# Row-sum kernel: a wider lead group of rows summed on ScalarE, with the last block's row split and the lead store's wait adjusted to match

A Trainium2 kernel in Tile, reviewed for correctness before it was run.

## The reference

~~~python
import numpy as np
def setup_inputs():
    batch, seq, dim = 32, 512, 1024
    return {
        "x": np.random.randn(batch, seq, dim).astype(np.float32),
        "multiplier": 0.5,
    }
def reference(x: np.ndarray, multiplier: float) -> np.ndarray:
    return (np.sum(x, axis=-1) * multiplier).astype(np.float32)
import numpy as _np_drawn
_drawn = setup_inputs
def setup_inputs():
    _np_drawn.random.seed(59236596)
    return _drawn()
~~~

## The kernel before

This version passed the check below.

~~~python
from contextlib import ExitStack
import concourse.bass as bass
import concourse.tile as tile
from concourse import mybir
from concourse._compat import with_exitstack
@with_exitstack
def kernel_body(
    ctx: ExitStack,
    tc: tile.TileContext,
    x: bass.AP,
    multiplier: float,
    out: bass.AP,
):
    nc = tc.nc
    tc.close()
    tc.compile()
    nc.switch_body("work")
    P = nc.NUM_PARTITIONS
    fp32 = mybir.dt.float32
    ADD = mybir.AluOpType.add
    x_flat = x.flatten_outer_dims()
    N, D = x_flat.shape
    rows = N // P
    out_flat = out.rearrange("b s -> (b s)")
    mul = float(multiplier)
    B = 16
    n_blocks = rows // B
    assert N == P * rows and rows == n_blocks * B
    own = rows - B
    tail = B - 1
    lead0 = P * (own + tail)
    x_rows = x_flat[0 : P * own, :].rearrange("(p c) d -> p c d", p=P)
    x_last = x_flat[P * own : lead0, :].rearrange("(p c) d -> p c d", p=P)
    x_lead = x_flat[lead0:N, :].rearrange("(p c) d -> p c d", p=P)
    out_rows = out_flat[0 : P * own].rearrange("(p c) -> p c", p=P)
    out_last = out_flat[P * own : lead0].rearrange("(p c) -> p c", p=P)
    out_lead = out_flat[lead0:N].rearrange("(p c) -> p c", p=P)
    def sbuf(name, *shape):
        return ctx.enter_context(nc.sbuf_tensor(name, list(shape), fp32)).ap()
    bufs = 3
    buf = [sbuf(f"xb{i}", P, B, D) for i in range(bufs)]
    sums = sbuf("sums", P, rows)
    res = sbuf("res", P, rows)
    cut = 608
    at = 640
    end = sbuf("end", P, at + D - cut)
    lead = sbuf("lead", P, 1, D)
    lead_res = sbuf("lead_res", P, 1)
    def sem(name):
        return nc.alloc_semaphore(name=name)
    dve_done = sem("dve_done")
    act_done = sem("act_done")
    counts = {"dve": 0, "act": 0}
    def marks(i, engine):
        s = dve_done if engine == "dve" else act_done
        i.then_inc(s, 1)
        counts[engine] += 1
        return counts[engine]
    def load(name, dst, src, free=None):
        landed = sem(name)
        i = nc.sync.dma_start(out=dst, in_=src)
        if free is not None:
            i.wait_op(dve_done, free, "sem-ge")
        i.then_inc(landed, 16)
        return landed
    def act_row(t, r, col):
        return nc.scalar.activation(
            out=t[:, r, :],
            in_=t[:, r, :],
            func=mybir.ActivationFunctionType.Copy,
            scale=mul,
            accum_out=res[:, col : col + 1],
        )
    def dve_sum(row, dst, scale):
        mid = row.shape[-1] // 2
        return nc.vector.tensor_tensor_reduce(
            out=row[:, 0:mid],
            in0=row[:, 0:mid],
            in1=row[:, mid:],
            scale=scale,
            scalar=0.0,
            op0=ADD,
            op1=ADD,
            accum_out=dst,
        )
    marks(nc.vector.memset(end[:, at - 2 : at], 0.0), "dve")
    freed = []
    lead_landed = load("lead_landed", lead, x_lead)
    for b in range(n_blocks - 1):
        c0 = b * B
        t = buf[b % bufs]
        landed = load(
            f"landed{b}",
            t,
            x_rows[:, c0 : c0 + B, :],
            freed[b - bufs] if b >= bufs else None,
        )
        h = B if b < n_blocks - 2 else B // 2
        if b == 0:
            nc.vector.wait_ge(lead_landed, 16)
            marks(dve_sum(lead[:, 0, :], lead_res, mul), "dve")
        nc.vector.wait_ge(landed, 16)
        done = marks(
            nc.vector.reduce_sum(
                out=sums[:, c0 : c0 + h], in_=t[:, 0:h, :], axis=mybir.AxisListType.X
            ),
            "dve",
        )
        freed.append(done)
        scaled = nc.vector.tensor_single_scalar(
            out=res[:, c0 : c0 + h],
            in_=sums[:, c0 : c0 + h],
            scalar=mul,
            op=mybir.AluOpType.mult,
        )
        scaled.wait_op(dve_done, done, "sem-ge")
        early_dve = marks(scaled, "dve")
        if h < B:
            nc.scalar.wait_ge(landed, 16)
            for r in range(h, B):
                i = act_row(t, r, c0 + r)
            early_act = marks(i, "act")
    c0 = (n_blocks - 1) * B
    t = buf[(n_blocks - 1) % bufs]
    nc.sync.wait_ge(dve_done, freed[n_blocks - 1 - bufs])
    pieces = [(0, 7), (7, 12), (12, 14)]
    landed = [
        load(f"landed_p{k}", t[:, lo:hi, :], x_last[:, lo:hi, :])
        for k, (lo, hi) in enumerate(pieces)
    ]
    landed_end = [
        load(f"landed_e{k}", end[:, to : to + hi - lo], x_last[:, tail - 1, lo:hi])
        for k, (to, lo, hi) in enumerate(((0, 0, cut), (at, cut, D)))
    ]
    nc.sync.wait_ge(dve_done, early_dve)
    early = nc.sync.dma_start(out=out_rows, in_=res[:, 0:own])
    early.wait_op(act_done, early_act, "sem-ge")
    early_stored = sem("early_stored")
    early.then_inc(early_stored, 16)
    lead_store = nc.sync.dma_start(out=out_lead, in_=lead_res)
    lead_stored = sem("lead_stored")
    lead_store.then_inc(lead_stored, 16)
    on_act = {4, 5, 6, 10, 11, 13}
    for k, (lo, hi) in enumerate(pieces):
        on = [r for r in range(lo, hi) if r in on_act]
        nc.scalar.wait_ge(landed[k], 16)
        for r in on:
            i = act_row(t, r, c0 + r)
        late_act = marks(i, "act") if k == len(pieces) - 1 else None
        on = [r for r in range(lo, hi) if r not in on_act]
        nc.vector.wait_ge(landed[k], 16)
        for r in on:
            dve_sum(t[:, r, :], res[:, c0 + r : c0 + r + 1], mul)
    nc.vector.wait_ge(landed_end[0], 16)
    first = dve_sum(end[:, 0:cut], end[:, at - 1 : at], 1.0)
    first.then_inc(landed_end[1], 1)
    final = dve_sum(end[:, at - 2 :], res[:, rows - 2 : rows - 1], mul)
    final.wait_op(landed_end[1], 17, "sem-ge")
    done = marks(final, "dve")
    nc.sync.wait_ge(act_done, late_act)
    store = nc.sync.dma_start(out=out_last, in_=res[:, own : own + tail])
    store.wait_op(dve_done, done, "sem-ge")
    stored = sem("stored")
    store.then_inc(stored, 16)
    nc.sync.wait_ge(early_stored, 16)
    nc.sync.wait_ge(lead_stored, 16)
    nc.sync.wait_ge(stored, 16)
    def start_loads_at_entry(nc_):
        entry, *rest = nc_.main_func.blocks
        is_sp = lambda i: i.engine == mybir.EngineType.SP
        is_load = lambda i: type(i).__name__ == "InstDMACopy"
        for block in rest:
            body = list(block.instructions)
            own = [i for i in body if is_sp(i)]
            if not any(is_load(i) for i in own):
                continue
            lead = []
            for i in own:
                if not is_load(i) or i.sync_info.on_wait:
                    break
                lead.append(i)
            names = {i.name for i in lead}
            block.instructions = [i for i in body if i.name not in names]
            head = list(entry.instructions)
            at = next(
                k for k, i in enumerate(head) if is_sp(i) and type(i).__name__ == "InstDrain"
            )
            entry.instructions = head[:at] + lead + head[at:]
            return
    nc.at_finalize(start_loads_at_entry)
_INS = ['x', 'multiplier']
_OUTS = [((32, 512), 'float32')]
_NUMBERS = {'multiplier': 0.5}
def kernel(**inputs):
    import numpy as _np
    import concourse.bacc as _bacc
    import concourse.tile as _tile
    from concourse import mybir as _mybir
    from concourse.bass_utils import run_bass_kernel_spmd as _run
    nc = _bacc.Bacc("TRN2", target_bir_lowering=False, num_devices=1)
    arrays, args = {}, []
    for name in _INS:
        if name in _NUMBERS:
            args.append(_NUMBERS[name])
            continue
        a = _np.ascontiguousarray(inputs[name])
        if a.dtype.kind in "iu":
            a = a.astype(_np.int64)
        arrays[f"in_{name}_dram"] = a
        args.append(nc.dram_tensor(f"in_{name}_dram", a.shape, _mybir.dt.from_np(a.dtype), kind="ExternalInput").ap())
    for i, (shape, dtype) in enumerate(_OUTS):
        dt = _mybir.dt.from_np(_np.dtype(dtype))
        args.append(nc.dram_tensor(f"out_{i}_dram", shape, dt, kind="ExternalOutput").ap())
    with _tile.TileContext(nc) as tc:
        kernel_body(tc, *args)
    r = _run(nc, [arrays], core_ids=[0])
    got = tuple(r.results[0][f"out_{i}_dram"] for i in range(len(_OUTS)))
    return got[0]
~~~

## The change

The kernel sums each row of a 16384 by 1024 fp32 matrix and scales it by 0.5, streaming blocks of 16 rows per partition through three buffers. This version enlarges the group loaded first from one row per partition to four (`L = 4`) and gives it to ScalarE, which is otherwise idle early on, so VectorE can begin on block 0 at once. The last block shrinks to twelve rows, in pieces of 5, 4 and 2 plus one split row. That leaves less work after the final load lands.

~~~diff
--- before.py
+++ after.py
@@ -26,9 +26,10 @@
     B = 16
     n_blocks = rows // B
     assert N == P * rows and rows == n_blocks * B
     own = rows - B
-    tail = B - 1
+    L = 4
+    tail = B - L
     lead0 = P * (own + tail)
     x_rows = x_flat[0 : P * own, :].rearrange("(p c) d -> p c d", p=P)
     x_last = x_flat[P * own : lead0, :].rearrange("(p c) d -> p c d", p=P)
     x_lead = x_flat[lead0:N, :].rearrange("(p c) d -> p c d", p=P)
@@ -43,10 +44,10 @@
     res = sbuf("res", P, rows)
     cut = 608
     at = 640
     end = sbuf("end", P, at + D - cut)
-    lead = sbuf("lead", P, 1, D)
-    lead_res = sbuf("lead_res", P, 1)
+    lead = sbuf("lead", P, L, D)
+    lead_res = sbuf("lead_res", P, L)
     def sem(name):
         return nc.alloc_semaphore(name=name)
     dve_done = sem("dve_done")
     act_done = sem("act_done")
@@ -62,15 +63,15 @@
         if free is not None:
             i.wait_op(dve_done, free, "sem-ge")
         i.then_inc(landed, 16)
         return landed
-    def act_row(t, r, col):
+    def act_row(t, r, dst):
         return nc.scalar.activation(
             out=t[:, r, :],
             in_=t[:, r, :],
             func=mybir.ActivationFunctionType.Copy,
             scale=mul,
-            accum_out=res[:, col : col + 1],
+            accum_out=dst,
         )
     def dve_sum(row, dst, scale):
         mid = row.shape[-1] // 2
         return nc.vector.tensor_tensor_reduce(
@@ -96,10 +97,12 @@
             freed[b - bufs] if b >= bufs else None,
         )
         h = B if b < n_blocks - 2 else B // 2
         if b == 0:
-            nc.vector.wait_ge(lead_landed, 16)
-            marks(dve_sum(lead[:, 0, :], lead_res, mul), "dve")
+            nc.scalar.wait_ge(lead_landed, 16)
+            for r in range(L):
+                i = act_row(lead, r, lead_res[:, r : r + 1])
+            lead_act = marks(i, "act")
         nc.vector.wait_ge(landed, 16)
         done = marks(
             nc.vector.reduce_sum(
                 out=sums[:, c0 : c0 + h], in_=t[:, 0:h, :], axis=mybir.AxisListType.X
@@ -117,14 +120,14 @@
         early_dve = marks(scaled, "dve")
         if h < B:
             nc.scalar.wait_ge(landed, 16)
             for r in range(h, B):
-                i = act_row(t, r, c0 + r)
+                i = act_row(t, r, res[:, c0 + r : c0 + r + 1])
             early_act = marks(i, "act")
     c0 = (n_blocks - 1) * B
     t = buf[(n_blocks - 1) % bufs]
     nc.sync.wait_ge(dve_done, freed[n_blocks - 1 - bufs])
-    pieces = [(0, 7), (7, 12), (12, 14)]
+    pieces = [(0, 5), (5, 9), (9, 11)]
     landed = [
         load(f"landed_p{k}", t[:, lo:hi, :], x_last[:, lo:hi, :])
         for k, (lo, hi) in enumerate(pieces)
     ]
@@ -137,25 +140,26 @@
     early.wait_op(act_done, early_act, "sem-ge")
     early_stored = sem("early_stored")
     early.then_inc(early_stored, 16)
     lead_store = nc.sync.dma_start(out=out_lead, in_=lead_res)
+    lead_store.wait_op(act_done, lead_act, "sem-ge")
     lead_stored = sem("lead_stored")
     lead_store.then_inc(lead_stored, 16)
-    on_act = {4, 5, 6, 10, 11, 13}
+    on_act = {3, 4, 7, 8, 10}
     for k, (lo, hi) in enumerate(pieces):
         on = [r for r in range(lo, hi) if r in on_act]
         nc.scalar.wait_ge(landed[k], 16)
         for r in on:
-            i = act_row(t, r, c0 + r)
+            i = act_row(t, r, res[:, c0 + r : c0 + r + 1])
         late_act = marks(i, "act") if k == len(pieces) - 1 else None
         on = [r for r in range(lo, hi) if r not in on_act]
         nc.vector.wait_ge(landed[k], 16)
         for r in on:
             dve_sum(t[:, r, :], res[:, c0 + r : c0 + r + 1], mul)
     nc.vector.wait_ge(landed_end[0], 16)
     first = dve_sum(end[:, 0:cut], end[:, at - 1 : at], 1.0)
     first.then_inc(landed_end[1], 1)
-    final = dve_sum(end[:, at - 2 :], res[:, rows - 2 : rows - 1], mul)
+    final = dve_sum(end[:, at - 2 :], res[:, own + tail - 1 : own + tail], mul)
     final.wait_op(landed_end[1], 17, "sem-ge")
     done = marks(final, "dve")
     nc.sync.wait_ge(act_done, late_act)
     store = nc.sync.dma_start(out=out_last, in_=res[:, own : own + tail])
~~~

## The check

The check is the build for the chip, then a run in the instruction-level simulator with its race detector on. The run must end, and the outputs must be finite and agree with the reference within bounds. The ways it can end:

A. it passes
B. a data race: two accesses to the same memory (SBUF, PSUM or DRAM) that nothing orders, a PSUM bank conflict among them
C. a semaphore race: a wait that different increments can meet, or an increment or clear that is not ordered with a wait and can change what the wait sees
D. deadlock or hang: instructions wait on each other for ever, whether the build finds the cycle, the simulator stops, or the run times out
E. NaN or inf turns up in an output or on the way
F. wrong values: finite, but they differ from the reference by more than the check allows
G. a read of memory that was never written or still holds another tile's data, or an access out of bounds
H. the build refuses the kernel: no space, an operand or instruction that the hardware rules do not allow, or a check of the builder such as low-precision accumulation
I. the chip stops the program with an error

## The review, before the run

**Sizes.** N = 16384, so `rows` = 128, `n_blocks` = 8, `own` = 112, `tail` = 12 and `lead0` = 15872. `x_lead` has 512 rows, four per partition, which matches `lead` [P, 4, D] and `lead_res` [P, 4].

**SBUF space.** This is the place that deserves the least trust. Every tensor is entered on `ctx` and stays live to the end, so the sizes add up. Per partition:
- `buf`: 3 × 16 × 1024 × 4 = 196608 bytes.
- `sums` and `res`: 512 each, 1024 together.
- `end`: (640 + 1024 − 608) × 4 = 4224.
- `lead`: 4 × 1024 × 4 = 16384, where it was 4096.
- `lead_res`: 16, where it was 4.

The total is 218256 bytes; the earlier version needed 205956. The Trainium skill's page "SBUF — State Buffer" gives 224 KiB active on trn2, less 16 KiB of DMA-descriptor scratch. That leaves about 208 KiB, or 212992 bytes.

The earlier version fitted with 7036 bytes to spare. The change adds 12300, so the new layout is 5264 bytes over. Padding can only make it worse. `lead` is allocated after the three buffers and `end`, when 201856 bytes are taken and 11136 remain for its 16384. `L = 2` would have fitted; `L = 4` does not.

The kernel issues no DMA from GpSimd, but nothing in it gives the scratch back: `Bacc("TRN2", ...)` is built with no such option. If the allocator offered the whole 229376 bytes, this would fit.

**act_done.** Lead is mark 1, block 6 is mark 2 and the last piece is mark 3. `early.wait_op(act_done, early_act, ...)` waits for 2, `lead_store.wait_op(act_done, lead_act, ...)` for 1, and the final SP wait for 3. All are reachable, and ScalarE meets the work in that order. Marking only the last ACTIVATE of a group is the pattern that already passed for block 6.

**dve_done.** Removing the lead mark shifts every later count by one. The counts are taken from `marks`, so `freed`, `early_dve` and `done` follow. The memset is mark 1, block 0's reduction is mark 2, and `scaled` waits for 2, so the memset stays ordered before later uses of `end`.

**Load semaphores.** Each load has its own and reaches 16. `landed_end[1]` gets 16 from the DMA and 1 from `first`, and `final` waits for 17. Unchanged and safe.

**Buffer reuse.** Block 7 uses `buf[1]`, last held by block 4, and SP waits for `freed[4]`. `lead` is loaded once and overwritten in place only by ScalarE after `nc.scalar.wait_ge(lead_landed, 16)`. Block 6's buffer is not reused.

**Hoisted loads.** The lead load and blocks 0 to 2 carry no wait and write separate tensors. Safe.

**Indices.** Pieces cover rows 0 to 10, and row 11 is the split row `tail - 1`. ScalarE takes 3, 4, 7, 8 and 10; VectorE takes 0, 1, 2, 5, 6 and 9. Each piece has at least one row on each engine. `final` writes column `own + tail - 1` = 123, and the last store reads 112 to 123, all written. Columns 124 to 127 of `res` are never written and never read.

**Stores.** The three output ranges are disjoint and cover all 16384 rows. The early store reads columns 0 to 111, ordered by `early_dve` and `early_act`.

**Numerics.** Moving rows to the ScalarE accumulator uses the same fp32 path that already passed. PSUM is not used.

Synchronisation and indexing hold up; the memory budget does not.

A 0.19, B 0.02, C 0.01, D 0.01, E 0.005, F 0.015, G 0.01, H 0.735, I 0.005

Forecast: H.

## The result

The version was refused by the build.

~~~text
AssertionError: ran out of SBUF while allocating tensor lead (dt.float32[128, 4, 1024]); need 16384B, have 10976B (base=218368, top=229344)
  line 219, in kernel: kernel_body(tc, *args)
  line 48, in kernel_body: lead = sbuf("lead", P, L, D)
  line 40, in sbuf: return ctx.enter_context(nc.sbuf_tensor(name, list(shape), fp32)).ap()
~~~

## The repair

A later version passed the same check. Against the failing version:

~~~diff
--- before.py
+++ after.py
@@ -45,7 +45,7 @@
     cut = 608
     at = 640
     end = sbuf("end", P, at + D - cut)
-    lead = sbuf("lead", P, L, D)
+    lead = buf[2]
     lead_res = sbuf("lead_res", P, L)
     def sem(name):
         return nc.alloc_semaphore(name=name)
@@ -57,11 +57,11 @@
         i.then_inc(s, 1)
         counts[engine] += 1
         return counts[engine]
-    def load(name, dst, src, free=None):
+    def load(name, dst, src, free=None, on=None):
         landed = sem(name)
         i = nc.sync.dma_start(out=dst, in_=src)
         if free is not None:
-            i.wait_op(dve_done, free, "sem-ge")
+            i.wait_op(dve_done if on is None else on, free, "sem-ge")
         i.then_inc(landed, 16)
         return landed
     def act_row(t, r, dst):
@@ -86,7 +86,7 @@
         )
     marks(nc.vector.memset(end[:, at - 2 : at], 0.0), "dve")
     freed = []
-    lead_landed = load("lead_landed", lead, x_lead)
+    lead_landed = load("lead_landed", lead[:, 0:L, :], x_lead)
     for b in range(n_blocks - 1):
         c0 = b * B
         t = buf[b % bufs]
@@ -94,7 +94,8 @@
             f"landed{b}",
             t,
             x_rows[:, c0 : c0 + B, :],
-            freed[b - bufs] if b >= bufs else None,
+            freed[b - bufs] if b >= bufs else lead_act if b == 2 else None,
+            act_done if b == 2 else None,
         )
         h = B if b < n_blocks - 2 else B // 2
         if b == 0:
~~~

## Which parts matter

Each of these was run through the same check:

- only the part of the repair at lines 48 to 48 (from `lead = sbuf("lead", P, L, D)`) of the failing version: was refused by the build ("AssertionError: in_.size() = 524288, out.size() = 2097152 in_.shape = (128, 4, 1024), out.shape = (128, 16, 1024) /   line 219, in kernel: kernel_body(tc, *args) /   line 89, in kernel_body: lead_landed = load("lead_landed", lead, x_lead)")
- the repair without its part at lines 64 to 64 (from `i.wait_op(dve_done, free, "sem-ge")`) of the failing version: failed with a data race ("RaceCondition: Single-core race (core 0) / WRITE(xb2) without proper synchronization with prior op WRITE(xb2) that updates lead_landed to 16, but this WRITE only waited on lead_landed >= 0. Both are SDMA packets (numbered per (queue, engine) ring, over the whole run, in the order their producers registered them): prior is packets on HWDGE queue of SP (qSPDynamicHW) engines 0,1,2,3,4,5,6,7,8,9,10,11,12,13,14,15 (#0 on engine 0); current is packets on HWDGE queue of SP (qSPDynamicHW) engines 0,1,2,3,4,5,6,7,8,9,10,11,12,13,14,15 (#3 on engine 0): same ring")
- the repair without its part at lines 89 to 89 (from `lead_landed = load("lead_landed", lead, x_lead)`) of the failing version: was refused by the build ("AssertionError: in_.size() = 524288, out.size() = 2097152 in_.shape = (128, 4, 1024), out.shape = (128, 16, 1024) /   line 220, in kernel: kernel_body(tc, *args) /   line 89, in kernel_body: lead_landed = load("lead_landed", lead, x_lead)")
- the repair without its part at lines 97 to 97 (from `freed[b - bufs] if b >= bufs else None,`) of the failing version: failed with a data race ("RaceCondition: Single-core race (core 0) / WRITE(xb2) without proper synchronization with prior op WRITE(xb2) that updates lead_landed to 16, but this WRITE only waited on lead_landed >= 0. Both are SDMA packets (numbered per (queue, engine) ring, over the whole run, in the order their producers registered them): prior is packets on HWDGE queue of SP (qSPDynamicHW) engines 0,1,2,3,4,5,6,7,8,9,10,11,12,13,14,15 (#0 on engine 0); current is packets on HWDGE queue of SP (qSPDynamicHW) engines 0,1,2,3,4,5,6,7,8,9,10,11,12,13,14,15 (#3 on engine 0): same ring")
- only the part of the repair at lines 60 to 60 (from `def load(name, dst, src, free=None):`) of the failing version: was refused by the build, as before
- only the part of the repair at lines 64 to 64 (from `i.wait_op(dve_done, free, "sem-ge")`) of the failing version: was refused by the build, as before

## Why

**Fault.** `L = 4` makes `lead = sbuf("lead", P, L, D)` four rows long where it used to be one, and SBUF has no room for it. `sbuf` enters every tensor on `ctx`, so nothing allocated earlier is released.

**Arithmetic, per partition.** Allocated before `lead`:
- three buffers of 16 × 1024 × 4 bytes: 196608;
- `sums` and `res`: 512 each;
- `end`, 1056 columns: 4224.

These add up to 201856 bytes. The tool reports `base=218368`, which is 16512 more: 16384 + 128. The 16384 equals the 16 KiB DMA-descriptor scratch that the Trainium skill's page "SBUF — State Buffer" subtracts. `top=229344` is 32 bytes below 224 KiB (229376). So 229344 − 218368 = 10976 bytes remain, the "have 10976B" of the message. `lead` asks for 4 × 1024 × 4 = 16384 and is 5408 short. With one row it asked for 4096 and fitted. The build stops at this line, before the `memset` or any load of `kernel_body` is recorded.

**Repair.** `lead = buf[2]` removes the allocation. The lead rows borrow the third streaming buffer, which stands idle until block 2's load. This line cures the space fault; the others make the borrowing legal.

- `lead[:, 0:L, :]` in the lead load is a matter of shape. `buf[2]` holds 16 rows and `x_lead` four. Line 48 alone, and the repair without line 89, were both refused with `in_.size() = 524288, out.size() = 2097152`.
- The new arguments at block 2's load restore an order that the separate tensor had made unnecessary. Block 2 now overwrites bytes that the lead load writes and ScalarE reads. `lead_act` is the `act_done` count after the last lead ACTIVATE, which itself follows `nc.scalar.wait_ge(lead_landed, 16)`. Without them (line 97), the run failed with a race between two writes of `xb2`.
- Line 64 makes `load` wait on the semaphore it is given. Without it the wait falls back to `dve_done` at the value `lead_act`, which is 1. The opening `memset` alone reaches that, so nothing orders the lead. The run showed the same race.
- Line 60 adds the `on` parameter that line 64 uses and block 2's call fills. Alone it was refused as before. The repair without it was not run.

The repair is a real cure: the tensor is gone and the reuse is ordered. It has a side effect in the code. Block 2's load now carries a wait, so `start_loads_at_entry` stops in front of it and hoists only the lead load and blocks 0 and 1.

**Not settled.** No run shows what the 128 bytes at the bottom and the 32 at the top are for. No timing is shown. `L = 2` would ask for 8192 bytes and fit by this arithmetic; not run.

## On a chip

No program reaches the chip, because the build refuses the kernel. At the reported base, `lead` would end at 234752, beyond the 229376 bytes that the Trainium skill's "SBUF — State Buffer" page gives as active on trn2, and that page calls the space above an unbacked address hole. Without the roughly 16 KiB below the first tensor the layout would fit, so the limit rests on that reservation; what an access into the hole would do is not shown.

## The review in hindsight

The review was right, and the deciding step was to add up every live tensor instead of looking at the changed line alone: "when 201856 bytes are taken and 11136 remain for its 16384". That named the tensor that was refused. The comparison with the passing version also carried weight: 7036 bytes spare against 12300 added.

The estimate differed from the tool by 160 bytes (11136 against 10976): 128 more at the bottom and 32 at the top. That is far too little to change the outcome. The review rightly kept open whether the 16 KiB was really withheld when no DMA is issued from GpSimd; the reported base shows that it is.

Its findings on synchronisation and indexing of the unchanged lines are supported by the repaired version, which kept those lines and passed.

## What to carry to other kernels

When a change widens a tensor, add up the bytes per partition of everything live at that point, and compare with 224 KiB less the 16 KiB of scratch and a little more. Count first how much the passing version left over.

When the space is won back by borrowing a buffer, slice it to the shape of the transfer and make the buffer's next load wait for the borrower's last use. Check which semaphore that wait names: the right number on the wrong semaphore can already be met by an unrelated instruction, as the run without line 64 shows.
